# Ordering of the token block sums with the normalised activations at the start of each seven-product FFN

A Trainium2 kernel in raw Bass, reviewed for correctness before it was run.

## The reference

~~~python
import math
import jax, jax.numpy as jnp
from jax import lax
import numpy as np
D_MODEL = 1024
BATCH = 1
SEQ = 512
DEPTH = 2
CTX_LEN = 256
GRID_W = 64
N_MOD = 9
ATTN_WIDTH = 512
CONV_WIDTH = 256
FOURIER_WIDTH = 256
MIX_WIDTH = ATTN_WIDTH + CONV_WIDTH + FOURIER_WIDTH
N_HEADS = 4
HEAD_DIM = 64
V_DIM = 2 * HEAD_DIM
QK_WIDTH = N_HEADS * 2 * HEAD_DIM
V_WIDTH = N_HEADS * V_DIM
ATTN_IN = 2 * QK_WIDTH + V_WIDTH
CONV_IN = 2 * CONV_WIDTH
IN_WIDTH = ATTN_IN + CONV_IN + FOURIER_WIDTH
CONV_K = 31
FOURIER_GROUPS = 4
FOURIER_GDIM = FOURIER_WIDTH // FOURIER_GROUPS
D_FF = 2816
ROPE_BASE = 10000.0
ROT_AXIS = HEAD_DIM // 2
Q_BLOCK = 128
EPS = 1e-6
kernel_name = "hybrid_diffattn_conformer_fnet_macaron_dit"
def rmsnorm(x, g):
    xf = x.astype(jnp.float32)
    y = xf * lax.rsqrt(jnp.mean(xf * xf, axis=-1, keepdims=True) + EPS)
    return (y * g.astype(jnp.float32)).astype(x.dtype)
def modulate(h, shift, scale):
    return h * (1 + scale) + shift
def swiglu(h, wg, wu, wd):
    return (jax.nn.silu(h @ wg) * (h @ wu)) @ wd
def axial_rope_tables(n):
    rows = n // GRID_W
    row = jnp.broadcast_to(jnp.arange(rows)[:, None], (rows, GRID_W)).reshape(-1)
    col = jnp.broadcast_to(jnp.arange(GRID_W)[None, :], (rows, GRID_W)).reshape(-1)
    inv = ROPE_BASE ** (-jnp.arange(0, ROT_AXIS, 2, dtype=jnp.float32) / ROT_AXIS)
    ang_r = row.astype(jnp.float32)[:, None] * inv
    ang_c = col.astype(jnp.float32)[:, None] * inv
    shp = (n, 1, 1, ROT_AXIS // 2)
    return (jnp.cos(ang_r).reshape(shp), jnp.sin(ang_r).reshape(shp),
            jnp.cos(ang_c).reshape(shp), jnp.sin(ang_c).reshape(shp))
def rotate(x, cos, sin):
    x1, x2 = jnp.split(x, 2, axis=-1)
    return jnp.concatenate([x1 * cos - x2 * sin, x2 * cos + x1 * sin], axis=-1)
def apply_axial_rope(x, rope):
    cos_r, sin_r, cos_c, sin_c = rope
    xf = x.astype(jnp.float32)
    out = jnp.concatenate([rotate(xf[..., :ROT_AXIS], cos_r, sin_r),
                           rotate(xf[..., ROT_AXIS:], cos_c, sin_c)], axis=-1)
    return out.astype(x.dtype)
def split_qkv(u):
    b, n = u.shape[0], u.shape[1]
    q = u[..., :QK_WIDTH].reshape(b, n, N_HEADS, 2, HEAD_DIM)
    k = u[..., QK_WIDTH:2 * QK_WIDTH].reshape(b, n, N_HEADS, 2, HEAD_DIM)
    v = u[..., 2 * QK_WIDTH:].reshape(b, n, N_HEADS, V_DIM)
    return q, k, v
def diff_scores_to_out(qb, k, v, lam):
    s = jnp.einsum('bhiqd,bhikd->bhiqk', qb, k, preferred_element_type=jnp.float32) * (HEAD_DIM ** -0.5)
    p = jax.nn.softmax(s, axis=-1)
    p_diff = p[:, :, 0] - lam * p[:, :, 1]
    return jnp.einsum('bhqk,bhkd->bhqd', p_diff.astype(v.dtype), v)
def diff_head_norm(o, g_subln, lam_init):
    o = rmsnorm(o, g_subln) * (1.0 - lam_init)
    return o.reshape(o.shape[0], o.shape[1], V_WIDTH)
def diff_attention(u_lat, u_ctx, lam, lam_init, g_subln, rope, need_ctx_out):
    b, n = u_lat.shape[0], u_lat.shape[1]
    q_l, k_l, v_l = split_qkv(u_lat)
    q_c, k_c, v_c = split_qkv(u_ctx)
    q_l = apply_axial_rope(q_l, rope)
    k_l = apply_axial_rope(k_l, rope)
    q_l = q_l.transpose(0, 2, 3, 1, 4)
    k_l = k_l.transpose(0, 2, 3, 1, 4)
    q_c = q_c.transpose(0, 2, 3, 1, 4)
    k_c = k_c.transpose(0, 2, 3, 1, 4)
    v_l = v_l.transpose(0, 2, 1, 3)
    v_c = v_c.transpose(0, 2, 1, 3)
    k_all = jnp.concatenate([k_l, k_c], axis=3)
    v_all = jnp.concatenate([v_l, v_c], axis=2)
    nb = n // Q_BLOCK
    q_blocks = jnp.moveaxis(q_l.reshape(b, N_HEADS, 2, nb, Q_BLOCK, HEAD_DIM), 3, 0)
    o = lax.map(lambda qb: diff_scores_to_out(qb, k_all, v_all, lam), q_blocks)
    o = o.transpose(1, 0, 3, 2, 4).reshape(b, n, N_HEADS, V_DIM)
    o_lat = diff_head_norm(o, g_subln, lam_init)
    o_ctx = None
    if need_ctx_out:
        oc = diff_scores_to_out(q_c, k_c, v_c, lam).transpose(0, 2, 1, 3)
        o_ctx = diff_head_norm(oc, g_subln, lam_init)
    return o_lat, o_ctx
def conformer_conv(u, w_dw, b_dw, g_ln, b_ln, w_pw, b_pw):
    a, gate = jnp.split(u, 2, axis=-1)
    y = a * jax.nn.sigmoid(gate)
    y = lax.conv_general_dilated(y, w_dw[:, None, :], window_strides=(1,),
                                 padding=[(CONV_K // 2, CONV_K // 2)],
                                 dimension_numbers=('NWC', 'WIO', 'NWC'),
                                 feature_group_count=CONV_WIDTH) + b_dw
    yf = y.astype(jnp.float32)
    mu = jnp.mean(yf, axis=-1, keepdims=True)
    var = jnp.mean(jnp.square(yf - mu), axis=-1, keepdims=True)
    yf = (yf - mu) * lax.rsqrt(var + EPS) * g_ln.astype(jnp.float32) + b_ln.astype(jnp.float32)
    y = jax.nn.silu(yf).astype(u.dtype)
    return y @ w_pw + b_pw
def fourier_mix(u, w_f, b_f):
    b, n = u.shape[0], u.shape[1]
    uf = u.astype(jnp.float32).reshape(b, n, FOURIER_GROUPS, FOURIER_GDIM)
    f = jnp.fft.fft2(uf, axes=(1, 3), norm='ortho').real
    f = f.reshape(b, n, FOURIER_WIDTH).astype(u.dtype)
    return f @ w_f + b_f
def ffn_sublayer(s, m, i, g, wg, wu, wd):
    h = modulate(rmsnorm(s, g), m[3 * i], m[3 * i + 1])
    return s + 0.5 * m[3 * i + 2] * swiglu(h, wg, wu, wd)
def hybrid_layer(x, ctx, mod_x, mod_c, p, lam_init, rope, need_ctx_out):
    mx = jnp.split(mod_x, N_MOD, axis=-1)
    mc = jnp.split(mod_c, N_MOD, axis=-1)
    x = ffn_sublayer(x, mx, 0, p['g_ffn1'], p['w1g'], p['w1u'], p['w1d'])
    ctx = ffn_sublayer(ctx, mc, 0, p['g_ffn1'], p['w1g'], p['w1u'], p['w1d'])
    h = modulate(rmsnorm(x, p['g_mix']), mx[3], mx[4])
    hc = modulate(rmsnorm(ctx, p['g_mix']), mc[3], mc[4])
    u = h @ p['w_in']
    uc = hc @ p['w_in']
    lam = (jnp.exp(jnp.sum(p['lq1'].astype(jnp.float32) * p['lk1'].astype(jnp.float32)))
           - jnp.exp(jnp.sum(p['lq2'].astype(jnp.float32) * p['lk2'].astype(jnp.float32)))
           + lam_init)
    a_lat, a_ctx = diff_attention(u[..., :ATTN_IN], uc[..., :ATTN_IN], lam, lam_init,
                                  p['g_subln'], rope, need_ctx_out)
    conv_args = (p['w_dw'], p['b_dw'], p['g_cln'], p['b_cln'], p['w_pw'], p['b_pw'])
    conv_lat = conformer_conv(u[..., ATTN_IN:ATTN_IN + CONV_IN], *conv_args)
    four_lat = fourier_mix(u[..., ATTN_IN + CONV_IN:], p['w_f'], p['b_f'])
    y = jnp.concatenate([a_lat, conv_lat, four_lat], axis=-1) @ p['w_out']
    x = x + mx[5] * y
    if need_ctx_out:
        conv_ctx = conformer_conv(uc[..., ATTN_IN:ATTN_IN + CONV_IN], *conv_args)
        four_ctx = fourier_mix(uc[..., ATTN_IN + CONV_IN:], p['w_f'], p['b_f'])
        yc = jnp.concatenate([a_ctx, conv_ctx, four_ctx], axis=-1) @ p['w_out']
        ctx = ctx + mc[5] * yc
        ctx = ffn_sublayer(ctx, mc, 2, p['g_ffn2'], p['w2g'], p['w2u'], p['w2d'])
    x = ffn_sublayer(x, mx, 2, p['g_ffn2'], p['w2g'], p['w2u'], p['w2d'])
    return x, ctx
def setup_inputs(seed: int = 0) -> dict:
    key = jax.random.key(seed)
    ks = jax.random.split(key, 40)
    f32 = jnp.float32
    def nrm(k, shape, scale):
        return jax.random.normal(k, shape, f32) * scale
    def gain(k, shape):
        return 1.0 + 0.02 * jax.random.normal(k, shape, f32)
    L = DEPTH
    return {
        "x": nrm(ks[0], (BATCH, SEQ, D_MODEL), 1.0),
        "c": nrm(ks[1], (BATCH, D_MODEL), 1.0),
        "ctx": nrm(ks[2], (BATCH, CTX_LEN, D_MODEL), 1.0),
        "c_ctx": nrm(ks[3], (D_MODEL,), 1.0),
        "w_ada": nrm(ks[4], (L, D_MODEL, N_MOD * D_MODEL), 0.5 * D_MODEL ** -0.5),
        "b_ada": nrm(ks[5], (L, N_MOD * D_MODEL), 0.01),
        "g_ffn1": gain(ks[6], (L, D_MODEL)),
        "g_mix": gain(ks[7], (L, D_MODEL)),
        "g_ffn2": gain(ks[8], (L, D_MODEL)),
        "w_ffn1_gate": nrm(ks[9], (L, D_MODEL, D_FF), D_MODEL ** -0.5),
        "w_ffn1_up": nrm(ks[10], (L, D_MODEL, D_FF), D_MODEL ** -0.5),
        "w_ffn1_down": nrm(ks[11], (L, D_FF, D_MODEL), D_FF ** -0.5),
        "w_ffn2_gate": nrm(ks[12], (L, D_MODEL, D_FF), D_MODEL ** -0.5),
        "w_ffn2_up": nrm(ks[13], (L, D_MODEL, D_FF), D_MODEL ** -0.5),
        "w_ffn2_down": nrm(ks[14], (L, D_FF, D_MODEL), D_FF ** -0.5),
        "w_in": nrm(ks[15], (L, D_MODEL, IN_WIDTH), D_MODEL ** -0.5),
        "lambda_q1": nrm(ks[16], (L, HEAD_DIM), 0.1),
        "lambda_k1": nrm(ks[17], (L, HEAD_DIM), 0.1),
        "lambda_q2": nrm(ks[18], (L, HEAD_DIM), 0.1),
        "lambda_k2": nrm(ks[19], (L, HEAD_DIM), 0.1),
        "g_subln": gain(ks[20], (L, V_DIM)),
        "w_dw": nrm(ks[21], (L, CONV_K, CONV_WIDTH), CONV_K ** -0.5),
        "b_dw": nrm(ks[22], (L, CONV_WIDTH), 0.01),
        "g_conv_ln": gain(ks[23], (L, CONV_WIDTH)),
        "b_conv_ln": nrm(ks[24], (L, CONV_WIDTH), 0.01),
        "w_pw": nrm(ks[25], (L, CONV_WIDTH, CONV_WIDTH), CONV_WIDTH ** -0.5),
        "b_pw": nrm(ks[26], (L, CONV_WIDTH), 0.01),
        "w_fourier": nrm(ks[27], (L, FOURIER_WIDTH, FOURIER_WIDTH), FOURIER_WIDTH ** -0.5),
        "b_fourier": nrm(ks[28], (L, FOURIER_WIDTH), 0.01),
        "w_out": nrm(ks[29], (L, MIX_WIDTH, D_MODEL), MIX_WIDTH ** -0.5),
        "g_final": gain(ks[30], (D_MODEL,)),
    }
def reference(x, c, ctx, c_ctx, w_ada, b_ada, g_ffn1, g_mix, g_ffn2,
              w_ffn1_gate, w_ffn1_up, w_ffn1_down, w_ffn2_gate, w_ffn2_up, w_ffn2_down,
              w_in, lambda_q1, lambda_k1, lambda_q2, lambda_k2, g_subln,
              w_dw, b_dw, g_conv_ln, b_conv_ln, w_pw, b_pw, w_fourier, b_fourier,
              w_out, g_final):
    n = x.shape[1]
    rope = axial_rope_tables(n)
    for l in range(DEPTH):
        lam_init = 0.8 - 0.6 * math.exp(-0.3 * l)
        mod_x = (jax.nn.silu(c) @ w_ada[l] + b_ada[l])[:, None, :]
        mod_c = (jax.nn.silu(c_ctx) @ w_ada[l] + b_ada[l])[None, None, :]
        p = dict(g_ffn1=g_ffn1[l], g_mix=g_mix[l], g_ffn2=g_ffn2[l],
                 w1g=w_ffn1_gate[l], w1u=w_ffn1_up[l], w1d=w_ffn1_down[l],
                 w2g=w_ffn2_gate[l], w2u=w_ffn2_up[l], w2d=w_ffn2_down[l],
                 w_in=w_in[l], lq1=lambda_q1[l], lk1=lambda_k1[l],
                 lq2=lambda_q2[l], lk2=lambda_k2[l], g_subln=g_subln[l],
                 w_dw=w_dw[l], b_dw=b_dw[l], g_cln=g_conv_ln[l], b_cln=b_conv_ln[l],
                 w_pw=w_pw[l], b_pw=b_pw[l], w_f=w_fourier[l], b_f=b_fourier[l],
                 w_out=w_out[l])
        x, ctx = hybrid_layer(x, ctx, mod_x, mod_c, p, lam_init, rope,
                              need_ctx_out=(l < DEPTH - 1))
    return rmsnorm(x, g_final)
_drawn_inputs = setup_inputs
def setup_inputs(seed=0):
    import zlib
    import numpy as np
    out = dict(_drawn_inputs(seed))
    spreads = {}
    factors = {'b_ada': 3.601,
     'g_ffn1': 8.0,
     'g_mix': 8.0,
     'g_ffn2': 8.0,
     'lambda_q1': 2.947,
     'lambda_k1': 4.965,
     'lambda_q2': 6.335,
     'lambda_k2': 64.0,
     'g_subln': 53.634,
     'b_dw': 64.0,
     'g_conv_ln': 64.0,
     'b_conv_ln': 64.0,
     'b_pw': 64.0,
     'b_fourier': 64.0,
     'g_final': 7.822}
    for name, (base, spread) in spreads.items():
        noise = np.random.default_rng([zlib.crc32(name.encode()), seed]).standard_normal(out[name].shape)
        drawn = base * np.exp(spread * noise) if base else spread * noise
        out[name] = __import__('jax').numpy.asarray(drawn.astype(out[name].dtype))
    for name, factor in factors.items():
        out[name] = (out[name] * factor).astype(out[name].dtype)
    return out
~~~

## The kernel before

This version failed with a data race:

~~~text
RaceCondition: Single-core race (core 0)
WRITE(h_sum_76) without proper synchronization with prior op READ(tn_87) which is DVE instruction #1167, but this WRITE is only synchronized with DVE instructions through #1166.
Prior Instruction I-19852 : DVE TensorScalarPtr wait:S[h_hi_done]>=47 out=[dt.float32r@h_lo_51_set+4608:[[6144, 128], [1, 512]]] in=[dt.float32@tn_87_set:[[1536, 128], [1, 512]], dt.float32@mod_62_set+108:[[288, 128], [1, 1]], dt.float32@h_hi_50_set+4608:[[6144, 128], [1, 512]]] op0=AluOpType.add reverse0=False op1=AluOpType.subtract reverse1=False apply_transpose=False is_tensor_scalar_addr=False is_scalar_tensor_tensor=True is_tensor_tensor_scan=False negate_second_output=False  update:S[h_ready]++1
Current Instruction I-19858 : DVE TensorTensor out=[dt.float32@h_sum_76_set:[[6144, 128], [1, 3072]]] in=[dt.float32@h_hi_50_set:[[6144, 128], [384, 2], [768, 4], [1, 384]], dt.float32@h_lo_51_set:[[6144, 128], [384, 2], [768, 4], [1, 384]]] op=AluOpType.add  update:S[h_summed]++1
~~~

Parts that the change does not touch are left out, as marked.

~~~python
import math
from contextlib import ExitStack
import numpy as np
import concourse.bass as bass
from concourse import mybir
DEPTH = 2
D = 1024
LAT, CTX = 512, 256
TOK = LAT + CTX
KD = D // 128
FF = 2816
GW = 256
NG = FF // GW
HEADS = 4
HD = 64
QKW = 512
CONVW = 256
TAPS = 31
HALF = TAPS // 2
INW = 2304
EPS = 1e-6
GRID_W = 64
RAWS = 2
LOOPS = (NG - 3) // 2
CHUNK = 512
CHUNKS = 12
RING_START = 4
TILE = 2048
LINE = HALF + LAT + HALF + CTX + HALF
BOTH = ((0, LAT), (LAT, CTX))
ONLY_LAT = ((0, LAT),)
C_LAT = HALF
C_CTX = HALF + LAT + HALF
ROW = {}
# ... lines 35 to 39 left out
NROW = _at
NADA = 9 * D // 512
FIRST_BLOCKS = (0, 1, 2, 3, 4, 5)
BEFORE, BETWEEN = FIRST_BLOCKS[:4], FIRST_BLOCKS[4:]
SIDE_GROUPS = ({g: (0, 6 + g) for g in range(NG)}, {g: (1, g - 1) if g else (0, NADA - 1) for g in range(NG - 1)},
               {g: (1, 9 + g) for g in range(NG - 2)}, {})
PAIRS = 3
FIRST_EVENT, SECOND_EVENT, LAST_EVENT = 4, 4, 1
FAST = (0, 1, 2)
HN = TOK // 2
HK = KD // 2
PRODUCTS = (1, 6, 5, 7, 2, 3, 4)
SUM_OF = {5: 0, 6: 1, 3: 2}
T_ORDER = (6, 5, 7, 4)
T_OF = {5: 0, 6: 1, 7: 2, 4: 3}
SUM_NUMBER = {5: 1, 6: 2, 7: 3, 3: 4}
def segs_of(norm):
    return ONLY_LAT if norm >= 5 else BOTH
PIECES = ((0, LAT, 0), (LAT, CTX, 1), (0, LAT // 2, 0), (LAT // 2, LAT // 2, 0))
# ... lines 59 to 88 left out
T_LAG, O_LAG, OT_LAG = 2, 3, 9
BATCH = 4
# ... lines 91 to 101 left out
OUT_ORDER = (2, 3, 0, 1)
class Plan:
# ... lines 104 to 149 left out
    def ada(self, blocks):
        def bank(i):
            return (self.bank + i) % 8 if blocks is BETWEEN else None
        for n, b in enumerate(blocks):
# ... lines 154 to 156 left out
            if b == 3:
                self.tile(("G", 0, 0))
# ... lines 159 to 164 left out
    def halved_tile(self, w, f, g):
        self.tile((w, f, g), split=False)
        for p in PRODUCTS:
            self.part((w, f, g, p), 1)
    def down_tile(self, f, g):
        self.tile(("D", f, g), split=False)
# ... lines 171 to 194 left out
    def fast_ffn(self, f):
        after = (1, 3, 4)[f]
        if f:
            self.tile(("G", f, 0))
        for key in (("U", f, 0), ("G", f, 1), ("U", f, 1)):
            self.tile(key)
# ... lines 201 to 238 left out
    def ffn(self, f):
# ... lines 240 to 260 left out
        if f:
            self.tile(("G", f, 0))
        self.tile(("U", f, 0))
        gate_up(0)
        for g in range(1, NG):
            self.tile(("G", f, g))
            self.tile(("U", f, g))
            self.tile(("D", f, g - 1))
            gate_up(g)
            down(g - 1)
        self.tile(("D", f, NG - 1))
# ... lines 272 to 279 left out
    def mix(self, l):
# ... lines 281 to 283 left out
        for v in range(2):
            self.tile(("K", l, v))
# ... lines 286 to 290 left out
        for c in range(2):
            self.tile(("conv", l, c))
# ... lines 293 to 296 left out
        for v in range(2):
            self.tile(("Q", l, v))
# ... lines 299 to 302 left out
        for v in range(2):
            self.tile(("V", l, v))
# ... lines 305 to 307 left out
        self.tile(("four", l))
# ... lines 309 to 311 left out
        for k in ("C", "S"):
            self.tile((k, l), split=False)
# ... lines 314 to 349 left out
        for v in range(4):
            self.tile(("out", l, v))
# ... lines 352 to 372 left out
POOL_SPLITS = {1: (("K", 0, 0), ("K", 0, 1)), 2: (("U", 1, 0),), 3: (("G", 2, 0), ("U", 2, 0)),
               4: (("K", 1, 0), ("K", 1, 1)), 5: (("U", 3, 0),)}
POOL_TILES = [key for keys in POOL_SPLITS.values() for key in keys]
def trunk(nc, a):
    F, R = mybir.dt.float32, mybir.dt.float32r
    ALU, ACT, AX = mybir.AluOpType, mybir.ActivationFunctionType, mybir.AxisListType
    plan = Plan()
    ctx = ExitStack()
    with ctx:
# ... lines 382 to 416 left out
        E = (used[0] + 31) // 32 * 32
        N = E + 16 * S3
# ... lines 419 to 488 left out
        ps = ctx.enter_context(nc.psum_tensor("ps", [128, 8, 512], F))
        pflat = ps[:].rearrange("p b n -> p (b n)")
        def sem(name):
            return ctx.enter_context(nc.semaphore(name))
# ... lines 493 to 527 left out
        h_hi_done = sem("h_hi_done")
        h_ready = sem("h_ready")
        hid_hi_done = sem("hid_hi_done")
        hid_ready = sem("hid_ready")
# ... lines 532 to 629 left out
        NORM_OF = (0, 2, 3, 5)
# ... lines 631 to 836 left out
        def _(pool):
# ... lines 838 to 922 left out
            for q in range(3 * DEPTH + 1):
# ... lines 924 to 930 left out
                for s, j in square_order(q):
# ... lines 932 to 940 left out
                    nc.gpsimd.tensor_tensor(sqsum[:, o:o + n], sqsum[:, o:o + n], sq[:, j % 2, o:o + n], ALU.add)\
                        .then_inc(squares_added, 1)
                if q in NORM_OF[:len(FAST)]:
                    fast_ffn(NORM_OF.index(q))
        VECTORS = ((NROW, vstage[:, 0, :]), (NROW, vstage[:, 1, :]), (128, tapstage[:]), (3 * KD, vstage[:, 2, :]))
        mm = nc.tensor.matmul
# ... lines 947 to 953 left out
        def _(pe):
            def wait_h(q, j, s):
                pe.wait_ge(h_ready, hcount(q, j, s))
            def wait_split(key, g=None, it=None):
                pe.wait_ge(w_split, split_number(key) if g is None else lin(split_number, key, g, it))
# ... lines 959 to 997 left out
            def ffn(f):
                q = NORM_OF[f]
                ss = segs_of(q)
                def halved(w, g, it=None):
# ... lines 1002 to 1409 left out
        def _(act):
# ... lines 1411 to 1465 left out
            def ffn(f, nxt):
                ss = segs_of(NORM_OF[f])
                def hidden(g, it=None):
                    pieces = sorted(last_slots(f)) if g == 0 else range(len(ss))
# ... lines 1470 to 1754 left out
                        copy_p(i - T_LAG, 1)
                    if i < len(us):
                        exponent(i, 1)
                    if i in (4, 7, 10):
                        split(("out", l, (4, 7, 10).index(i)))
                split(("out", l, 3))
                q = 3 * l + 2
                first, second = seg_order(q)
                for j in range(4):
                    square(q, second, j)
                    square(q, first, j)
                split(("G", 2 * l + 1, 0))
                for j in range(4, KD):
                    square(q, first, j)
                square(q, second, 4)
                root(q, first)
                high(q, first, (0, 1))
                square(q, second, 5)
                split(("U", 2 * l + 1, 0))
                high(q, first, (2, 3, 4))
                square(q, second, 6)
                high(q, first, (5, 6, 7))
                square(q, second, 7)
                root(q, second)
                high(q, second)
            def take_vector(i, dst):
                wait_products(act, ("vec", i))
                act_fn(dst, ps[:, bank_of(("vec", i)), 0:VECTORS[i][0]], ACT.Copy).then_inc(bank_free[bank_of(("vec", i))], 1)
            take_vector(3, ccol[:].rearrange("p i k -> p (i k)"))
            act.wait_ge(pool_const, 2)
            wait_freed(act, ("vec", 3))
            act.wait_ge(pad_zeroed, 1)
            for v in range(2):
                act_fn(cpad[:, :, v], ccol[:, v, :], ACT.Silu).then_inc(cpad_ready, 1)
                act_fn(ccol[:, v, :], ccol[:, v, :], ACT.Silu).then_inc(cpad_ready, 1)
            ada(BEFORE)
            act.wait_ge(lam_dot, 1)
            act_fn(lamw[:, 0:2 * DEPTH], lamw[:, 0:2 * DEPTH], ACT.Exp).then_inc(lam_exp, 1)
            high(0, 1, (0,))
            split(("U", 0, 0))
            high(0, 1, (1,))
            high(0, 1, range(2, KD))
            high(0, 0, range(0, 5))
            ada(BETWEEN)
            high(0, 0, range(5, KD))
            for l in range(DEPTH):
                ffn(2 * l, [("K", l, 0), ("K", l, 1)])
                mix(l)
                ffn(2 * l + 1, [("G", 2 * l + 2, 0), ("U", 2 * l + 2, 0)] if l < DEPTH - 1 else [])
            for i, t in enumerate(OUT_ORDER):
                if i >= 2:
                    act.wait_ge(out_landed[i % 2], 16 * (i // 2))
                for half in range(2):
                    key = ("xout", t, half)
                    wait_products(act, key)
                    act_fn(onat[:, i % 2, 512 * half:512 * half + 512], pt(key), ACT.Copy)\
                        .then_inc(bank_free[bank_of(key)], 1)
        dve_ = nc.vector
        tt, stt = dve_.tensor_tensor, dve_.scalar_tensor_tensor
        @block.vector
        def _(dve):
            steps = [0]
            def step(ins):
                ins.then_inc(dve_step, 1)
                steps[0] += 1
                return steps[0]
            def settle(back=0):
                if steps[0] - back > 0:
                    dve.wait_ge(dve_step, steps[0] - back)
            def split(key, g=None, it=None):
                k0 = key if g is None else key(g)
                s = plan.split[k0]
                if g is None and s and split_keys[s - 1] in POOL_TILES:
                    dve.wait_ge(w_split, s)
                dve.wait_ge(w_hi_done, high_number(key) if g is None else lin(high_number, key, g, it))
                tt(in_ring(w_lo, k0), raw_of(k0)[:], in_ring(w_hi, k0).bitcast(F), ALU.subtract).then_inc(w_split, 1)
            def over_rms(q, s):
                o, n = PIECES[s][:2]
                wait_freed(dve, ("stat", q, s))
                step(dve_.reciprocal(rstd[:, o:o + n], std[:, o:o + n]))
                settle()
            def scaled(q, s, js=range(KD)):
                o, n, v = PIECES[s]
                for j in js:
                    if j >= 2:
                        dve.wait_ge(h_ready, hcount(q, j - 2, s))
                    stt(out=tn[:, j % 2, o:o + n], in0=xT[:, j, o:o + n], scalar=amul[:, q // 3, q % 3, j, v:v + 1],
                        in1=rstd[:, o:o + n], op0=ALU.mult, op1=ALU.mult).then_inc(t_done, 1)
                    if j:
                        low(q, s, j - 1)
                    if j == KD - 1:
                        low(q, s, j)
            def low(q, s, j):
                o, n, v = PIECES[s]
                dve.wait_ge(h_hi_done, hcount(q, j, s))
                stt(out=h_lo[:, j, o:o + n], in0=tn[:, j % 2, o:o + n], scalar=mod[:, q // 3, 24 * (q % 3) + j, v:v + 1],
                    in1=h_hi[:, j, o:o + n].bitcast(F), op0=ALU.add, op1=ALU.subtract).then_inc(h_ready, 1)
            def ada(blocks):
                for b in blocks:
                    key = ("adaT", 0, b)
                    wait_products(dve, key)
                    dve_.tensor_copy(mod[:, 0, 4 * b:4 * b + 4, :],
                                     ps[:, bank_of(key), 0:8].rearrange("p (j v) -> p j v", v=2)).then_inc(bank_free[bank_of(key)], 1)
                    if b == 1:
                        over_rms(0, 1)
                        over_rms(0, 0)
                        split(("G", 0, 0))
                for b in blocks:
                    wait_freed(dve, ("adaT", 0, b))
            def shift_scale(l, i):
                m = slice(24 * i, 24 * i + 16)
                for v in range(2):
                    step(tt(mod[:, l, m, v], mod[:, l, m, v], vcol[:, l, m], ALU.add))
                settle()
                g0 = ROW[("g_ffn1", "g_mix", "g_ffn2")[i]][0]
                for v in range(2):
                    step(stt(out=amul[:, l, i, :, v], in0=mod[:, l, 24 * i + 8:24 * i + 16, v], scalar=1.0,
                             in1=vcol[:, l, g0:g0 + KD], op0=ALU.add, op1=ALU.mult))
                settle()
            def gates(l, i, a_=0, b_=KD):
                m = slice(24 * i + 16 + a_, 24 * i + 16 + b_)
                for v in range(2):
                    step(tt(mod[:, l, m, v], mod[:, l, m, v], vcol[:, l, m], ALU.add))
                settle()
                step(dve_.tensor_scalar(gate[:, l, i, a_:b_, :], mod[:, l, m, :], 1.0 if i == 1 else 0.5, None, ALU.mult))
                settle()
            def ffn(f):
                ss = segs_of(NORM_OF[f])
                i = 2 * (f % 2)
                def side(n, ks, it=None):
                    if n not in SIDE_GROUPS[f]:
                        return
                    vs, number_ = streams((f, n)), side_number((f, n))
                    def counted(value, step_):
                        return value if it is None else it * step_ + value
                    for k in ks:
                        dve.wait_ge(side_landed[k % 2], counted(64 * number_ + 16 * (k // 2 + 1), 128))
                        for v in range(vs):
                            c = ccol[:, v, k:k + 1]
                            if k == 0:
                                ins = dve_.tensor_scalar(side_acc[:, v, :], side_raw[0][:], c, None, ALU.mult)
                            else:
                                dve.wait_ge(side_summed, counted(side_ops((f, n)) + vs * (k - 1) + v + 1, 2 * KD * vs))
                                ins = stt(out=side_acc[:, v, :], in0=side_raw[k % 2][:], scalar=c, in1=side_acc[:, v, :],
                                          op0=ALU.mult, op1=ALU.add)
                            ins.then_inc(side_summed, 1)
                def side_end(n, it=None):
                    if n not in SIDE_GROUPS[f]:
                        return
                    of = lambda x: ("side", f, x)
                    (l, b), vs = SIDE_GROUPS[f][n], streams((f, n))
                    wait_products(dve, of, n, it)
                    done = side_number((f, n))
                    if done:
                        dve.wait_ge(side_done, done if it is None else it * 2 + done)
                    dve_.transpose(side_col[:].rearrange("p j n -> p (j n)")[:, 0:128 * vs], ps[:, bank_of(of(n)), 0:128 * vs])\
                        .then_inc(bank_free[bank_of(of(n))], 1)
                    wait_freed(dve, of, n, it)
                    at_ = 4 * b if it is None else it * 8 + 4 * b
                    dve_.tensor_copy(mod[:, l, bass.ds(at_, 4), 0:vs],
                                     side_col[:, 0:4 * vs, 0].rearrange("p (v j) -> p j v", v=vs)).then_inc(side_done, 1)
                def hidden(g, it=None):
                    pieces = sorted(last_slots(f)) if g == 0 else range(len(ss))
                    for c in range(2):
                        n0 = 2 * NG * f + 2 * g + c + 1
                        if n0 > 2:
                            dve.wait_ge(hid_ready, n0 - 2 if it is None else it * 4 + (n0 - 2))
                        for s, (o, n) in [(s, PIECES[s][:2]) for s in pieces]:
                            wait_freed(dve, lambda x: ("g", f, x, c, s), g, it)
                            wait_products(dve, lambda x: ("u", f, x, c, s), g, it)
                            tt(prod[:, c, o:o + n], sil[:, c, o:o + n], pt(("u", f, g, c, s), n), ALU.mult)\
                                .then_inc(bank_free[bank_of(("u", f, g, c, s))], 1)
                        dve.wait_ge(hid_hi_done, n0 if it is None else it * 4 + n0)
                        e = ss[-1][0] + ss[-1][1]
                        tt(hid_lo[:, g % 2, c, 0:e], prod[:, c, 0:e], hid_hi[:, g % 2, c, 0:e].bitcast(F), ALU.subtract)\
                            .then_inc(hid_ready, 1)
                def add(g, js, it=None):
                    for j, s in down_order(len(ss)):
                        if j not in js:
                            continue
                        o, n = ss[s]
                        wait_products(dve, lambda x: ("d", f, x, j, s), g, it)
                        stt(out=xT[:, j, o:o + n], in0=pt(("d", f, g, j, s), n), scalar=gate[:, f // 2, i, j, s:s + 1],
                            in1=xT[:, j, o:o + n], op0=ALU.mult, op1=ALU.add)\
                            .then_inc(bank_free[bank_of(("d", f, g, j, s))], 1)
                def add_one(j, s):
                    o, n, v = PIECES[s]
                    key = ("d", f, NG - 1, j, s)
                    wait_products(dve, key)
                    stt(out=xT[:, j, o:o + n], in0=pt(key, n), scalar=gate[:, f // 2, i, j, v:v + 1],
                        in1=xT[:, j, o:o + n], op0=ALU.mult, op1=ALU.add).then_inc(bank_free[bank_of(key)], 1)
                def groups(g, it=None):
                    hidden(g, it)
                    add(g - 1, range(0, 2), it)
                    split(lambda x: ("G", f, x), g + 1, it)
                    add(g - 1, range(2, 4), it)
                    split(lambda x: ("U", f, x), g + 1, it)
                    add(g - 1, range(4, KD), it)
                    split(lambda x: ("D", f, x), g, it)
                def token_sums():
                    for i in range(2):
                        x = slice(HK * i, HK * i + HK)
                        view = lambda y: y[:, x, :].bitcast(F).rearrange("p k (h n) -> p h k n", h=2)
                        tt(h_sum[:, 2 * i:2 * i + 2], view(h_hi), view(h_lo), ALU.add).then_inc(h_summed, 1)
                def token_blocks():
                    dve.wait_ge(h_summed, 2 * f + 2)
                    b11, b12, b21, b22 = (h_sum[:, i] for i in range(4))
                    t1, t2, t3, t4 = (t_sum[:, i] for i in range(4))
                    tt(t1, b12, b11, ALU.subtract).then_inc(t_made, 1)
                    tt(t3, b22, b12, ALU.subtract).then_inc(t_made, 1)
                    dve.wait_ge(t_made, 4 * f + 1)
                    tt(t2, b22, t1, ALU.subtract).then_inc(t_made, 1)
                    dve.wait_ge(t_made, 4 * f + 3)
                    tt(t4, b21, t2, ALU.subtract).then_inc(t_made, 1)
                def token_low():
                    for i, p in enumerate(T_ORDER):
                        n = T_OF[p]
                        dve.wait_ge(t_high, 4 * f + i + 1)
                        tt(t_lo[:, n], t_sum[:, n], t_hi[:, n].bitcast(F), ALU.subtract).then_inc(t_ready, 1)
                def low_part(w, p, g, it=None):
                    key = lambda x: (w, f, x, p)
                    dve.wait_ge(w_hi_done, lin(high_number, key, g, it))
                    tt(ring_part(w_lo, key(g)), part_source(key(g)), ring_part(w_hi, key(g)).bitcast(F), ALU.subtract)\
                        .then_inc(w_split, 1)
                def low(w, ps_, g, it=None):
                    for p in ps_:
                        low_part(w, p, g, it)
                def weight_sum(w, g, ns_, it=None):
                    for n in ns_:
                        make_sum(dve, tt, w, g, n, f, it)
                def block_of(w, g):
                    return slots_of(sil) if w == "G" else pair_prod[g % 2]
                def bank_add(w, p, out, src, g, it=None):
                    key = lambda x: (w + "p", f, x, p)
                    dst = block_of(w, g)
                    wait_products(dve, key, g, it)
                    tt(dst[:, out, :], pt(key(g), HN), dst[:, src, :], ALU.add).then_inc(bank_free[bank_of(key(g))], 1)
                def middle(w, g, it=None):
                    wait_freed(dve, lambda x: (w + "p", f, x, 1), g, it)
                    bank_add(w, 6, 2, 2, g, it)
                def corner(w, g, it=None):
                    wait_freed(dve, lambda x: (w + "p", f, x, 6), g, it)
                    bank_add(w, 7, 3, 2, g, it)
                    wait_freed(dve, lambda x: (w + "p", f, x, 5), g, it)
                    wait_freed(dve, lambda x: (w + "p", f, x, 7), g, it)
                    dst = block_of(w, g)
                    tt(dst[:, 3, :], dst[:, 3, :], dst[:, 1, :], ALU.add).then_inc(corner_done, 1)
                def right(w, g, it=None):
                    dve.wait_ge(corner_done, lin(lambda x: 2 * group_number(f, x) + (1 if w == "G" else 2), lambda x: x, g, it))
                    bank_add(w, 3, 1, 2, g, it)
                def lower(w, g, it=None):
                    wait_freed(dve, lambda x: (w + "p", f, x, 3), g, it)
                    bank_add(w, 4, 2, 2, g, it)
                def wait_sil(n, g, it=None):
                    dve.wait_ge(sil_done, lin(lambda x: 3 * group_number(f, x) + n, lambda x: x, g, it))
                def first_block(g, it=None):
                    key = lambda x: ("Up", f, x, 2)
                    wait_freed(dve, lambda x: ("Gp", f, x, 2), g, it)
                    wait_products(dve, key, g, it)
                    tt(pair_prod[g % 2][:, 0, :], slots_of(sil)[:, 0, :], pt(key(g), HN), ALU.mult)\
                        .then_inc(bank_free[bank_of(key(g))], 1)
                def right_block(g, it=None):
                    right("U", g, it)
                    wait_sil(2, g, it)
                    wait_freed(dve, lambda x: ("Up", f, x, 3), g, it)
                    x = pair_prod[g % 2][:, 1, :]
                    tt(x, x, slots_of(sil)[:, 1, :], ALU.mult).then_inc(prod_done, 1)
                def lower_blocks(g, it=None):
                    lower("U", g, it)
                    wait_sil(3, g, it)
                    wait_freed(dve, lambda x: ("Up", f, x, 4), g, it)
                    x = pair_prod[g % 2][:, 2:4, :]
                    tt(x, x, slots_of(sil)[:, 2:4, :], ALU.mult).then_inc(prod_done, 1)
                def hid_low(g, it=None):
                    for c in range(2):
                        dve.wait_ge(hid_hi_done, lin(lambda x: hid_number(f, x, c), lambda x: x, g, it))
                        x = slice(2 * c, 2 * c + 2)
                        src = slots_of(sil) if g == 1 else pair_prod[g % 2]
                        tt(pair_lo[g % 2][:, x, :], src[:, x, :], pair_hi[g % 2][:, x, :].bitcast(F), ALU.subtract)\
                            .then_inc(hid_ready, 1)
                def half_add(x, js, it=None):
                    for j in js:
                        for half, pieces in ((0, ((0, HN, 0),)), (1, ((HN, LAT - HN, 0), (LAT, CTX, 1)))):
                            key = lambda y: ("d", f, y, j, half)
                            wait_products(dve, key, x, it)
                            for o, n, v in pieces:
                                at_ = o - HN * half
                                ins = stt(out=xT[:, j, o:o + n], in0=ps[:, bank_of(key(x)), at_:at_ + n],
                                          scalar=gate[:, f // 2, i, j, v:v + 1], in1=xT[:, j, o:o + n], op0=ALU.mult, op1=ALU.add)
                            ins.then_inc(bank_free[bank_of(key(x))], 1)
                def std_prod(g, c):
                    for s in range(2):
                        o, n = PIECES[s][:2]
                        key = ("u", f, g, c, s)
                        wait_freed(dve, ("g", f, g, c, s))
                        wait_products(dve, key)
                        tt((sil if g else prod)[:, c, o:o + n], sil[:, c, o:o + n], pt(key, n), ALU.mult)\
                            .then_inc(bank_free[bank_of(key)], 1)
                def pair(x, it=None):
                    y, z, p, q, last = x + 1, x + 2, x - 2, x - 1, x == NG - 1
                    if x > 2:
                        lower_blocks(x - 1, it)
                    low("D", (2,), p, it)
                    side(p, (0,), it)
                    low("D", (3,), p, it)
                    middle("G", x, it)
                    if x > 2:
                        hid_low(x - 1, it)
                    low("D", (0, 1), q, it)
                    side(p, (1,), it)
                    corner("G", x, it)
                    low("D", (2, 3), q, it)
                    weight_sum("U", x, (1, 2), it)
                    right("G", x, it)
                    low("U", (1,), x, it)
                    side(p, (2,), it)
                    lower("G", x, it)
                    low("U", (6,), x, it)
                    side(p, (3,), it)
                    low("U", (5,), x, it)
                    side(p, (4,), it)
                    if (f, x) == (1, 2):
                        dve.wait_ge(side_done, side_number((0, NG - 1)) + 1)
                        gates(0, 2, 0, 4)
                    half_add(p, (0, 1), it)
                    side(p, (5,), it)
                    low("U", (7, 2), x, it)
                    side(p, (6,), it)
                    half_add(p, (2, 3), it)
                    low("U", (3,), x, it)
                    side(p, (7,), it)
                    side_end(p, it)
                    if (f, x) == (1, 2):
                        dve.wait_ge(side_done, side_number((1, 0)) + 1)
                        gates(0, 2, 4, KD)
                    side(q, (0, 1) if last else (0,), it)
                    if not last:
                        low("U", (4,), x, it)
                        low("G", (1,), y, it)
                    else:
                        low("U", (4,), x)
                        low("D", (0,), x)
                    half_add(p, (4, 5), it)
                    side(q, (2, 3) if last else (1,), it)
                    if not last:
                        low("G", (6,), y, it)
                        side(q, (2,), it)
                        low("G", (5,), y, it)
                        half_add(p, (6, 7), it)
                        low("G", (7, 2), y, it)
                    else:
                        side(q, (4, 5))
                        low("D", (1, 2), x)
                        half_add(p, (6, 7))
                        low("D", (3,), x)
                        side(q, (6, 7))
                        middle("U", x)
                        side_end(q)
                        side(x, (0, 1))
                        corner("U", x)
                        side(x, (2, 3))
                        first_block(x)
                        right_block(x)
                        side(x, (4, 5))
                        lower_blocks(x)
                        hid_low(x)
                        side(x, (6, 7))
                        return
                    middle("U", x, it)
                    low("G", (3,), y, it)
                    side(q, (3,), it)
                    low("G", (4,), y, it)
                    corner("U", x, it)
                    first_block(x, it)
                    weight_sum("U", y, (3, 4), it)
                    low("U", (1,), y, it)
                    right_block(x, it)
                    low("U", (6,), y, it)
                    lower_blocks(x, it)
                    low("U", (5, 7), y, it)
                    middle("G", y, it)
                    hid_low(x, it)
                    low("U", (2,), y, it)
                    weight_sum("G", z, (1, 2), it)
                    low("U", (3,), y, it)
                    corner("G", y, it)
                    low("U", (4,), y, it)
                    low("G", (1,), z, it)
                    side(q, (4,), it)
                    right("G", y, it)
                    weight_sum("G", z, (3, 4), it)
                    low("G", (6,), z, it)
                    lower("G", y, it)
                    low("G", (5,), z, it)
                    side(q, (5,), it)
                    low("G", (7,), z, it)
                    side(q, (6,), it)
                    middle("U", y, it)
                    low("G", (2,), z, it)
                    low("G", (3,), z, it)
                    side(q, (7,), it)
# ... lines 2156 to 2480 left out
LAM_INIT = [0.8 - 0.6 * math.exp(-0.3 * l) for l in range(DEPTH)]
SEED = float(0x5F3759DF)
SWAP = [(i + 16) % 32 for i in range(32)]
SMALL = ("dft_cos", "dft_sin", "dft_cos_ctx", "dft_sin_ctx")
# ... lines 2485 to 2511 left out
WEIGHTS = ("x", "ctx", "w_ada", "w_ffn1_gate", "w_ffn1_up", "w_ffn1_down", "w_ffn2_gate", "w_ffn2_up", "w_ffn2_down",
           "w_in", "w_pw", "w_fourier", "w_out")
def kernel(**inputs):
# ... lines 2515 to 2526 left out
    a = {k: nc.dram_tensor(f"in_{k}", v.shape, mybir.dt.from_np(v.dtype), kind="ExternalInput").ap() for k, v in arr.items()}
    a["out"] = nc.dram_tensor("out_0", (1, LAT, D), mybir.dt.float32, kind="ExternalOutput").ap()
# ... lines 2529 to 2532 left out
~~~

## The change

At the start of each fast FFN the Vector engine adds the high and low halves of the normalised activations into `h_sum`, whose storage overlaps the norm's scratch `tn`. The change makes `token_sums` wait on `h_ready` until all sixteen low halves of that FFN's norm are finished. The sums then read complete data and write only after the last `tn` readers have retired. The count is taken from the norm number, `NORM_OF[f]`.

~~~diff
--- before.py
+++ after.py
@@ -1951,8 +1951,9 @@
                     split(lambda x: ("U", f, x), g + 1, it)
                     add(g - 1, range(4, KD), it)
                     split(lambda x: ("D", f, x), g, it)
                 def token_sums():
+                    dve.wait_ge(h_ready, 16 * NORM_OF[f] + 16)
                     for i in range(2):
                         x = slice(HK * i, HK * i + HK)
                         view = lambda y: y[:, x, :].bitcast(F).rearrange("p k (h n) -> p h k n", h=2)
                         tt(h_sum[:, 2 * i:2 * i + 2], view(h_hi), view(h_lo), ALU.add).then_inc(h_summed, 1)
~~~

## The check

The check is the build for the chip, then a run in the instruction-level simulator with its race detector on. The run must end, and the outputs must be finite and agree with the reference within bounds. The ways it can end:

A. it passes
B. a data race: two accesses to the same memory (SBUF, PSUM or DRAM) that nothing orders, a PSUM bank conflict among them
C. a semaphore race: a wait that different increments can meet, or an increment or clear that is not ordered with a wait and can change what the wait sees
D. deadlock or hang: instructions wait on each other for ever, whether the build finds the cycle, the simulator stops, or the run times out
E. NaN or inf turns up in an output or on the way
F. wrong values: finite, but they differ from the reference by more than the check allows
G. a read of memory that was never written or still holds another tile's data, or an access out of bounds
H. the build refuses the kernel: no space, an operand or instruction that the hardware rules do not allow, or a check of the builder such as low-precision accumulation
I. the chip stops the program with an error

## The review, before the run

**What the old failure shows.** The reported reader has `mod` offset 108. That is column 54 = 24*2 + 6, so it is `low(2, 0, 6)`, in the norm before f=1. In `scaled`, the j=7 trip issues the `tn` write, then `low(q, s, 6)`, then `low(q, s, 7)`, with no later wait on those two. The wait on `h_hi_done` inside `low` for j=7 proves only what ACT saw through `t_done`, which is the j=7 `tn` write, and this matches "through #1166". So two `tn` reads were open, and so were two `h_lo` writes that the second `h_sum` add reads. Program order on one engine does not close this. The Trainium skill's "VectorE: DVE Perf Modes" says that the drain between operations does not make a same-engine read-after-write safe.

**The count.** `FAST = (0, 1, 2)` and `NORM_OF = (0, 2, 3, 5)`, so the new waits are 16, 48 and 64. The old message has `h_hi_done >= 47` for q=2, j=6, s=0. That is 32 from two earlier norms, 8 from the context piece and 7 from this one, so there are sixteen per norm and q=2 ends at 48. Norm 3 uses `BOTH` as well, because `segs_of` narrows only at 5, so it ends at 64. In the code shown only `low` raises `h_ready`, once per (j, s), all on the Vector queue. No increment of a later norm can meet the wait early.

**Hang.** Every increment needed is issued earlier on the same queue, since the sums need all of `h_lo`. Those increments depend on ACT's `high`, which needs `t_done` and not `h_sum`. No cycle is added, and f=0 asks for 16, already due.

**Other users of the `h_sum` bytes.**
- ACT's `tn` reads are behind the `h_hi_done` wait of the last `low`.
- The last `rstd` read shown is the j=7 `tn` write, which that same wait covers.
- The `rstd` write is in `over_rms`, and `over_rms` settles.
- PE's mix reads precede the statistic matmuls and the residual adds.

What else overlaps `h_sum` is in omitted lines.

**After the sums.** `token_blocks` waits `2 * f + 2` on `h_summed`. `t2` waits `4 * f + 1`, which covers `t1`. `t4` waits `4 * f + 3`, which covers `t1`, `t3` and `t2`. `token_low` follows `T_ORDER` against `t_high`. All are scaled by f and already ran for f=0.

**Paths not yet exercised.** The old run stopped at the start of f=1, so f=1, f=2, the second mix, f=3 and the output are unproven here. The f=1 special case is the deferred gate work in `pair`.
- Gate columns 64 to 67 are block 16, from f=0 group 10. The wait `side_number((0, NG - 1)) + 1` covers them before `half_add(p, (0, 1))`.
- Columns 68 to 71 are block 17, from f=1 group 0. They come after `side_end(p)` and the wait `side_number((1, 0)) + 1`, and before `half_add(p, (4, 5))`. The earlier `half_add(p, (2, 3))` needs only the first four.

Both gate calls settle. This deferral plausibly also explains why f=1 had no incidental settle before `token_sums`. The new wait restores that ordering directly.

**Side streams in loops.** The fixed per-trip step needs a constant stream count. For f=1 the looped groups use layer-1 blocks 1 to 6, and for f=2 blocks 11 to 16. The reference's need for context modulation makes each range uniform.

**Shapes and numerics.** The change touches no operand. The token view is two halves of 384 by four feature tiles, matching the 3072 elements written. The seven-product form with high and low parts adds some rounding ahead of sharp softmaxes, a small risk.

**Least trusted place.** It is the overlap of FFN, norm and mix storage at f=1 and f=2, where a second missing same-engine wait would surface only now. Nothing in the visible lines shows one.

Chances: A 0.62, B 0.20, C 0.03, D 0.04, E 0.01, F 0.06, G 0.02, H 0.01, I 0.01.

Forecast: A

## The result

The version read memory that it had not written, or went out of bounds.

~~~text
RuntimeError: Attempt to read data for sbuf tensor mod_62 (id: 19) accessed memory that's uninitialized
~~~

## The repair

A later version passed the same check. Against the failing version:

~~~diff
--- before.py
+++ after.py
@@ -1857,32 +1857,34 @@
                                      ps[:, bank_of(key), 0:8].rearrange("p (j v) -> p j v", v=2)).then_inc(bank_free[bank_of(key)], 1)
                     if b == 1:
                         over_rms(0, 1)
                         over_rms(0, 0)
                         split(("G", 0, 0))
                 for b in blocks:
                     wait_freed(dve, ("adaT", 0, b))
             def shift_scale(l, i):
                 m = slice(24 * i, 24 * i + 16)
-                for v in range(2):
+                vs = 1 if l == DEPTH - 1 and i == 2 else 2
+                for v in range(vs):
                     step(tt(mod[:, l, m, v], mod[:, l, m, v], vcol[:, l, m], ALU.add))
                 settle()
                 g0 = ROW[("g_ffn1", "g_mix", "g_ffn2")[i]][0]
-                for v in range(2):
+                for v in range(vs):
                     step(stt(out=amul[:, l, i, :, v], in0=mod[:, l, 24 * i + 8:24 * i + 16, v], scalar=1.0,
                              in1=vcol[:, l, g0:g0 + KD], op0=ALU.add, op1=ALU.mult))
                 settle()
             def gates(l, i, a_=0, b_=KD):
                 m = slice(24 * i + 16 + a_, 24 * i + 16 + b_)
-                for v in range(2):
+                vs = 1 if l == DEPTH - 1 and i else 2
+                for v in range(vs):
                     step(tt(mod[:, l, m, v], mod[:, l, m, v], vcol[:, l, m], ALU.add))
                 settle()
-                step(dve_.tensor_scalar(gate[:, l, i, a_:b_, :], mod[:, l, m, :], 1.0 if i == 1 else 0.5, None, ALU.mult))
+                step(dve_.tensor_scalar(gate[:, l, i, a_:b_, 0:vs], mod[:, l, m, 0:vs], 1.0 if i == 1 else 0.5, None, ALU.mult))
                 settle()
             def ffn(f):
                 ss = segs_of(NORM_OF[f])
                 i = 2 * (f % 2)
                 def side(n, ks, it=None):
                     if n not in SIDE_GROUPS[f]:
                         return
                     vs, number_ = streams((f, n)), side_number((f, n))
                     def counted(value, step_):
~~~

## Which parts matter

Each of these was run through the same check:

- only the part of the repair at lines 1866 to 1866 (from `for v in range(2):`) of the failing version: read memory that it had not written, or went out of bounds, as before
- only the part of the repair at lines 1876 to 1879 (from `for v in range(2):`) of the failing version: read memory that it had not written, or went out of bounds, as before
- the repair without its part at lines 1870 to 1870 (from `for v in range(2):`) of the failing version: read memory that it had not written, or went out of bounds, as before
- the repair without its part at lines 1876 to 1879 (from `for v in range(2):`) of the failing version: read memory that it had not written, or went out of bounds, as before

## Why

**The fault.** The helpers `shift_scale` and `gates` process both modulation streams in every layer, but part of layer 1 of `mod` has been written for stream 0 only when they run. The added `dve.wait_ge(h_ready, 16 * NORM_OF[f] + 16)` is not involved. These reads were already in the kernel, whose earlier run had stopped at the race reported in the f=1 token sums.

**Who writes layer 1.** `ada` writes only `mod[:, 0, ...]`. Apart from the in-place adds of the two helpers, the one visible writer of layer 1 is `side_end`, into `mod[:, l, bass.ds(at_, 4), 0:vs]` with `vs = streams((f, n))`. The body of `streams` is left out, but the reference and the repair's conditions both point to the same values. In the last layer `need_ctx_out` is false, so the context uses `mc[0]` to `mc[4]` only. Each chunk of 1024 takes eight columns, so stream 1 is needed for columns 0 to 39, which are blocks 0 to 9. Blocks 10 to 17, columns 40 to 71, get one stream. `SIDE_GROUPS[2]` brings them in at f=2, groups 1 to 8.

**Who reads it.** A partition of `mod` holds 2 × 72 × 2 = 288 elements, and layer 1 starts at 144. The unwritten elements are the odd offsets 225 to 287, 32 in all. For layer 1, whose calls are in omitted lines, the helpers' `for v in range(2)` would cover them so:
- `gates(1, 1)`: columns 40 to 47.
- `shift_scale(1, 2)`: columns 48 to 63 in the first loop, and 56 to 63 again in the `amul` loop.
- `gates(1, 2)`: columns 64 to 71, and again through `mod[:, l, m, :]` in the `tensor_scalar`.

The adds are in place, so each reads the missing column before anything writes it. The simulator stops there and names `mod_62`.

**What the runs decide.**
- With only the `gates` part (1876 to 1879) the same error remains, so `shift_scale` reads unwritten data as well.
- With only line 1866 the error remains, because the second loop and `gates` are unchanged.
- The repair without line 1870 fails. Once the first loop skips stream 1, the `amul` loop itself reads the unwritten columns.
- The repair without 1876 to 1879 fails, so at least one `gates` call in layer 1 with `i` of 1 or 2 reads them.

The change at 1866 defines `vs` and narrows the first loop. The repair without it was not run. That loop reads columns 48 to 63 of stream 1 before anything could have written them, so it should be needed too. Inside the `gates` part, the loop and the `tensor_scalar` slice were not tested apart.

**Cure or silence.** It is a cure. It removes arithmetic on values that are neither produced nor used. For f=3, `segs_of(5)` is `ONLY_LAT`, and every piece of the latent tokens carries `v` of 0. The visible readers of `amul`, `mod` and `gate` there therefore take stream 0. The reference adds no gated context output in the last layer's mix. Zeroing the columns would also stop the message, but would leave useless work (not run).

**Not settled.** The calls of these helpers for layer 1 are in lines left out, so which instruction raised the error first is unknown. The race did not recur, and the repair leaves the new wait in place.

## On a chip

Probably no harm to the output: the instructions are elementwise, and whatever bytes lie in stream 1 would spread only to stream 1 of `mod`, `amul` and `gate`, which no visible reader uses for those columns. This rests on the code shown and on the reference's unused context output in the last layer; the mix's own use of the gate is left out, and nothing shown says what unwritten SBUF holds on a chip.

## The review in hindsight

The review handled the race correctly: the counts 16, 48 and 64 were right, and the race did not come back. It also said that f=2, the second mix and f=3 were unproven.

The review stopped short at this sentence: "The reference's need for context modulation makes each range uniform." The sentence is right: layer-1 blocks 1 to 6 carry two streams and blocks 11 to 16 carry one. The review used that only to check a semaphore step. It did not ask who reads the other stream. The visible bodies point to the answer: `side_end` writes `0:vs`, while `shift_scale` and `gates` loop `for v in range(2)` whatever the layer, and `gates` reads `mod[:, l, m, :]` whole.

Gate columns were checked only for layer 0, in "Gate columns 64 to 67 are block 16", where both streams exist. The same column count for layer 1 would have left columns 40 to 71 of stream 1 without a writer. The review then put its least trust in storage overlap and gave G only 0.02.

## What to carry to other kernels

When a producer writes a variable extent such as `0:vs`, check every consumer of the buffer for the same extent, including helpers shared by all layers with a fixed `range(2)` or a full slice. The last layer, where some outputs are dropped, is the case to count. After a repair that lets a run go further, treat the code beyond the old stopping point as never checked, and look there for uninitialised reads as well as for races. One such mismatch can sit in several instructions: here each partial repair that was run failed as before.
